# A change to a kernel

A Trainium2 kernel in raw Bass. Each change is traced through the code before it is run; then its result is given, and at the end why.

## The inputs

From the reference program:

~~~python
D_MODEL = 1024
BATCH = 1
SEQ = 512
DEPTH = 1
CHUNK = 64
MIX_WIDTH = D_MODEL
ATTN_WIDTH = MIX_WIDTH // 2
N_HEADS = 8
HEAD_DIM = ATTN_WIDTH // N_HEADS
POOL_WIDTH = MIX_WIDTH - ATTN_WIDTH
POOL_WINDOWS = (2, 4, 8, 16)
N_POOL_GROUPS = len(POOL_WINDOWS)
POOL_GROUP = POOL_WIDTH // N_POOL_GROUPS
IN_WIDTH = 3 * ATTN_WIDTH + N_HEADS + POOL_WIDTH
D_FF = -(-(8 * D_MODEL) // (3 * 256)) * 256
Q_BLOCK = 128
EPS = 1e-6
DEPTH_2 = 2
ROPE_THETA = 500000.0
NORM_EPS = 1e-6
N_MIXERS = 2
DA_HEADS = 8
DA_HEAD_DIM = D_MODEL // (2 * DA_HEADS)
DA_ROT = DA_HEAD_DIM // 4
MLA_HEADS = 16
MLA_Q_RANK = 384
MLA_KV_RANK = 256
MLA_NOPE = 64
MLA_ROPE = 32
MLA_V = 64
FFN_HIDDEN = 2816
CONV_WIDTH = 3
N_DA_LAYERS = (DEPTH_2 + N_MIXERS - 1) // N_MIXERS
N_MLA_LAYERS = DEPTH_2 // N_MIXERS
_drawn_inputs = setup_inputs
def setup_inputs(seed=0):
    out = dict(first_inputs(seed))
    for name, value in second_inputs(seed + 1).items():
        if name != "x":
            out[name + "_2"] = value
    return out
def setup_inputs(seed=0):
    import zlib
    import numpy as np
    out = dict(_drawn_inputs(seed))
    spreads = {}
    factors = {'attn_norm_g_2': 4.182,
     'ffn_norm_g_2': 6.633,
     'da_lam_q1_2': 8.0,
     'da_subln_g_2': 7.915,
     'mla_q_norm_g_2': 21.463,
     'mla_kv_norm_g_2': 23.728,
     'ffn_conv_b_2': 6.418,
     'final_norm_g_2': 32.286}
    for name, (base, spread) in spreads.items():
        noise = np.random.default_rng([zlib.crc32(name.encode()), seed]).standard_normal(out[name].shape)
        drawn = base * np.exp(spread * noise) if base else spread * noise
        out[name] = __import__('jax').numpy.asarray(drawn.astype(out[name].dtype))
    for name, factor in factors.items():
        out[name] = (out[name] * factor).astype(out[name].dtype)
    return out
~~~

## The kernel

This version passes the check below. Parts that the changes do not touch are left out, as marked.

~~~python
from contextlib import ExitStack
import concourse.bass as bass
from concourse import mybir
P = 128
S = 512
D = 1024
SLOT = 1024
FW = 528
EPS = 1e-6
PARTS = (range(0, 4), range(4, 8), range(8, 11))
BIG = float(2.0 ** 100)
F32 = mybir.dt.float32
# ... lines 13 to 27 left out
NT, NFS, NB, NRAW, NSP = 41, 9, 8, 2, 3
STN = 8
# ... lines 30 to 57 left out
        self.kind = kind
        for name, value in fields.items():
            object.__setattr__(self, name, value)
class Group:
    done = turned = two = False
# ... lines 63 to 66 left out
        self.i, self.free, self.ready = i, [], []
class Ring:
# ... lines 69 to 74 left out
    def put(self, s, *done):
        s.free = list(done)
        self.fr.append(s)
# ... lines 78 to 84 left out
def counts(items):
    out = []
    for x in items:
        if isinstance(x, list):
            out += counts(x)
        elif x is not None:
            out.append(x)
    return out
# ... lines 93 to 100 left out
def takes(kind, eng, f):
# ... lines 102 to 107 left out
    if eng == "pe":
# ... lines 109 to 112 left out
        if kind == "gemm_t":
# ... lines 114 to 129 left out
    if eng == "act":
        if kind in ("hi", "square"):
            return act(width_of(f["src"]), 0 if isinstance(f["scale"], float) else 1)
# ... lines 133 to 141 left out
    if eng == "dve":
        if kind == "lo":
            n = width_of(f["src"])
            return dve(n) if f["scale"] is None else 1.45 * dve(n) if f["from_x"] else 1.1 * dve(n)
# ... lines 146 to 159 left out
def build(nc, a, out):
    with ExitStack() as ctx:
# ... lines 162 to 169 left out
        R = sb("R", [P, NT, S], F32R)
        KT = sb("KT", [P, 16, S], F32R)
# ... lines 172 to 175 left out
        CN = sb("CN", [P, C_END], F32)
        VEC = sb("VEC", [P, V_END], F32)
        SM = sb("SM", [P, 672], F32)
        BK = [ctx.enter_context(nc.psum_tensor(f"bk{i}", [P, S], F32)) for i in range(NB)]
# ... lines 180 to 191 left out
        def emit(kind, **fields):
# ... lines 193 to 197 left out
            steps.append(Step(kind, fields))
# ... lines 199 to 204 left out
        def emit(kind, **fields):
# ... lines 206 to 216 left out
                        tiled[0] = kind == "pair"
# ... lines 218 to 220 left out
            steps.append(st)
            return st
        def step(kind, **fields):
            return kind, fields
# ... lines 225 to 233 left out
        def spawn(gen, rank=1):
            serial[0] += 1
            strands.append(Strand(gen, (rank, serial[0])))
            return strands[-1]
        def run():
            while strands:
# ... lines 240 to 250 left out
                for s in strands:
                    if s.next is not None:
                        eng = next(iter(SIGNALS[s.next[0]]))
                        can.append((begins(eng, s.next[1].get("after", ())), eng, s))
# ... lines 255 to 268 left out
        taken = {"gemm": 0, "one": 0}
        cap = {"gemm": NB, "one": 4, "kept": 0}
        def bank(use="one"):
# ... lines 272 to 277 left out
        def put_bank(b, *done):
            taken[b.use] -= 1
            banks.put(b, *done)
# ... lines 281 to 290 left out
        def fill(pair, n=0):
# ... lines 292 to 296 left out
        def ticket():
            t = Group()
            queue.append(t)
            return t
        def fill_by(t, pairs):
            while queue[0] is not t:
                yield None
            for p in pairs:
# ... lines 305 to 309 left out
        def halves(dst_h, dst_l, src, after, scale=None, free=(), from_x=False):
            hi = yield step("hi", dst=dst_h, src=src, scale=1.0 if scale is None else scale, after=counts([*after, *free]))
            lo = yield step("lo", dst=dst_l, src=src, high=dst_h, scale=scale, from_x=from_x, after=[hi.act])
            return lo.dve
        def split_pair(pair, src, after, scale=None, rows=slice(0, P), from_x=False):
            h, l = pair.h, pair.l
            lo = yield from halves(R[rows, h.i, :], R[rows, l.i, :], src, after, scale, h.free + l.free, from_x)
# ... lines 317 to 319 left out
        def chunk(nk, width, *pieces):
            chunks.append((nk, width, pieces))
        def wap(w, r0, nk, c0, cw):
            return w[r0:r0 + nk * P, c0:c0 + cw].rearrange("(t p) c -> p t c", p=P)
        w_in, w_out = a["w_in"][0], a["w_out"][0]
        w_gate, w_up, w_down = a["w_gate"][0], a["w_up"][0], a["w_down"][0]
        qkv, da_o = a["da_w_qkv_2"][0], a["da_w_o_2"][0]
        m_in, uq, ukv, m_o = a["mla_w_in_2"][0], a["mla_w_uq_2"][0], a["mla_w_ukv_2"][0], a["mla_w_o_2"][0]
        up2, dn2 = a["ffn_w_up_2"], a["ffn_w_down_2"]
        def plan_qk(w, g, qo, ko, nks=(2, 2, 2, 2)):
            k = 0
            for n in nks:
                chunk(n, 512, (0, wap(w, k * P, n, qo + g * 256, 256)), (256, wap(w, k * P, n, ko + g * 256, 256)))
                k += n
        def plan_v(w, g, vo, extra):
            if extra:
                for k, n in ((0, 3), (3, 3), (6, 2)):
                    chunk(n, 264, (0, wap(w, k * P, n, vo + g * 256, 256)), (256, wap(w, k * P, n, extra, 8)))
            else:
                for k in (0, 4):
                    chunk(4, 256, (0, wap(w, k * P, 4, vo + g * 256, 256)))
        def plan_rows(w, r0, nk, cs=(0, 512)):
            for c in cs:
                for k in range(0, nk, 2):
                    chunk(2, 512, (0, wap(w, r0 + k * P, 2, c, 512)))
        def plan_last_rows(w, r0):
            for k in (0, 1):
                chunk(1, 1024, (0, wap(w, r0 + k * P, 1, 0, 1024)))
        def plan_ffn(part, pieces, down, kept=False):
            for fb in PARTS[part]:
                for k in range(0, 8, 2):
                    chunk(2, 512, *[(256 * n, wap(w, k * P, 2, o + 256 * fb, 256)) for n, (w, o) in enumerate(pieces)])
            if kept:
                for k in range(0, 2 * len(PARTS[part]), 2):
                    for c in (0, 512):
                        chunk(2, 512, (0, wap(down, PARTS[part][0] * 256 + k * P, 2, c, 512)))
            else:
                plan_rows(down, PARTS[part][0] * 256, 2 * len(PARTS[part]))
        for g in (0, 1):
            plan_qk(w_in, g, 0, 512, (2, 2, 2, 2) if g else (1, 1, 2, 2, 2))
            plan_v(w_in, g, 1024, 1536 if g == 0 else 0)
        for k in range(0, 8, 2):
            chunk(2, 512, (0, wap(w_in, k * P, 2, 1544, 512)))
        plan_rows(w_out, 0, 2)
        plan_rows(w_out, 256, 2, (0,))
        chunk(4, 128, (0, a["w_pool"][0].rearrange("g c d -> c g d")))
        plan_rows(w_out, 256, 2, (512,))
        plan_rows(w_out, 512, 4)
        for part in range(len(PARTS)):
# ... lines 369 to 375 stand in the diff
        for part in range(len(PARTS)):
            plan_ffn(part, ((up2[0], 0), (up2[0], 2816)), dn2[0])
        for k in range(0, 8, 2):
            chunk(2, 384, (0, wap(m_in, k * P, 2, 0, 384)))
        for k, n in ((0, 3), (3, 3), (6, 2)):
            chunk(n, 288, (0, wap(m_in, k * P, n, 384, 288)))
        for g in range(4):
            chunk(2, 384, (0, wap(uq, 0, 2, g * 384, 384)))
            chunk(1, 384, (0, wap(uq, 256, 1, g * 384, 384)))
            chunk(2, 512, (0, wap(ukv, 0, 2, g * 512, 512)))
            if g == 2:
                plan_rows(m_o, 0, 2)
        for g in (1, 2):
            plan_rows(m_o, g * 256, 2)
        plan_last_rows(m_o, 768)
        for part in range(len(PARTS)):
            plan_ffn(part, ((up2[1], 0), (up2[1], 2816)), dn2[1], part == len(PARTS) - 1)
        landed, lands, w_split, w_low, w_used = [], {}, {}, {}, {}
        kept = len(chunks) - 2 * len(PARTS[-1])
        def home(n):
# ... lines 396 to 398 left out
            pairs = [KT[:, 2 * q:2 * q + 2, :].rearrange("p a c -> p (a c)") for q in range(8)]
            pairs += [PT[:, x, y * SLOT:y * SLOT + SLOT] for x in (0, 1) for y in (0, 1)]
            return pairs[j], pairs[len(PARTS[-1]) * 2 + j]
        raw_cnt = [0] * NRAW
        for n, (nk, width, pieces) in enumerate(chunks):
            raw_cnt[n % NRAW] += 16 * len(pieces)
            landed.append(raw_cnt[n % NRAW])
# ... lines 406 to 434 left out
        def gemm_f(X, nk_total, nm, evict, m0=0):
            bk, k = [None] * nm, 0
            while k < nk_total:
                n, nk, split = yield from weights()
                xs = [X[k + j] for j in range(nk)]
                while any(x.ready is None for x in xs):
# ... lines 441 to 451 left out
        def gemm_t(X, nk_total, width, evict):
            bk, k = [None] * 4, 0
            while k < nk_total:
                n, nk, split = yield from weights()
                xs = [X[k + j] for j in range(nk)]
                while any(x.ready is None for x in xs):
                    yield None
                for t in range(4):
                    if bk[t] is None:
                        bk[t] = yield from bank("gemm")
                    st = yield step("gemm_t", n=n, t=t, bank=bk[t].i, width=width, xs=[(x.h.i, x.l.i) for x in xs], start=k == 0,
                                    stop=k + nk == nk_total, after=counts([split, *[x.ready for x in xs], *(bk[t].free if k == 0 else [])]))
                    if t == 3:
                        w_used[n] = st.pe
                    if k + nk == nk_total:
                        spawn(evict(t, bk[t], st.pe))
                k += nk
# ... lines 469 to 477 left out
        class Norm:
            rooted = spread = b = None
            shut, uses, squared, late = False, 0, None, False
            def __init__(self, g=0, split=True, cols=None, sq_cols=None, bc=True, inv_d=1.0 / D, scaled=False):
# ... lines 482 to 485 left out
                self.X = [Pair() for _ in range(8)] if split else []
# ... lines 487 to 493 left out
            def make(self, f):
                yield from fill(self.X[f])
                sc = self.cols[:, f:f + 1] if self.cols is not None else col(self.g + f)
                yield from split_pair(self.X[f], XT[:, f, :], x_done[f], sc, from_x=True)
            def square(self, f, which):
                sc = 1.0 if which == 0 else self.sq_cols[:, f:f + 1]
                while self.late and any(x.ready is None for x in self.X):
                    yield None
                s = yield from fslot()
                sq = yield step("square", dst=FS[:, s.i, 0:S], src=XT[:, f, :], scale=sc, after=counts([x_done[f], s.free]))
# ... lines 504 to 515 left out
            def total(self):
# ... lines 517 to 526 left out
                o, rooted = yield from root(BK[bk.i][:, 0:4], 4, r.inv_d, [st.pe])
                if n == 2:
                    q = small(8)
                    st = yield step("both_in", q=q, r=o, x=BK[bk.i][:, 4:8], after=[rooted])
                    put_bank(bk, st.dve)
# ... lines 532 to 534 left out
                    r.rooted = st.dve
                else:
                    put_bank(bk, rooted)
                    r.r = r.r1 = o
                    if r.scaled:
                        r.r8 = small(4)
                        st = yield step("eighth", dst=r.r8, src=o, after=[rooted])
                        rooted = st.dve
                    r.rooted = rooted
# ... lines 544 to 546 left out
                st = yield step("over", bank=bk.i, r=r.r1, after=counts([bk.free, r.rooted]))
# ... lines 548 to 551 left out
                put_bank(bk, st.act)
# ... lines 553 to 560 left out
            def free_x(self, *done):
                for pair in self.X:
                    drop(pair, *done)
        x_done = [[] for _ in range(8)]
        def add_x(nxt=None):
            def ev(m, bk, done):
                st = yield step("add", m=m, bank=bk.i, after=counts([done, x_done[m]]))
                x_done[m] = [st.dve]
                put_bank(bk, st.dve)
# ... lines 570 to 572 left out
        def residual(O, nk, nxt=None):
            for c in (0, 1):
                yield from gemm_f(O, nk, 4, add_x(nxt), m0=4 * c)
            for pair in O:
                drop(pair, newest_use())
        def last_residual(O, nxt):
            ws, add = [], add_x(nxt)
            for ms in (range(6), range(6, 8)):
                bk = {}
                for k in (0, 1):
                    if len(ws) == k:
                        ws.append((yield from weights()))
                    n, _, split = ws[k]
                    while O[k].ready is None:
                        yield None
                    for m in ms:
                        if k == 0:
                            bk[m] = yield from bank("gemm")
                        st = yield step("gemm_f", n=n, m=m, bank=bk[m].i, xs=[(O[k].h.i, O[k].l.i)], start=k == 0, stop=k == 1,
                                        after=counts([split, O[k].ready, *(bk[m].free if k == 0 else [])]))
# ... lines 593 to 596 left out
            for pair in O:
# ... lines 598 to 616 left out
        N = Norm(g=V_N1)
        flags = Group()
        flags.consts = flags.vec = flags.conv = False
        def warm():
# ... lines 621 to 625 left out
            put_bank(b, st.pe)
        def x_in(f):
# ... lines 628 to 631 left out
            if f < 4:
                tok_free.append(turned.pe)
# ... lines 634 to 638 left out
            yield from fill(N.X[f])
            cut = yield from split_pair(N.X[f], BK[b.i][:, :], [turned.pe], col(V_N1 + f))
            spawn(x_copy(f, b, cut))
        def x_copy(f, b, cut):
            st = yield step("x_copy_a" if f % 2 else "x_copy_v", f=f, bank=b.i, after=[cut])
            x_done[f] = [st.act if f % 2 else st.dve]
            put_bank(b, *x_done[f])
            cap["one"] = 4
            N.feed(f, made=True)
        def vectors(lo, hi):
            b = yield from bank()
            st = yield step("vec", bank=b.i, src=FS[0:hi, stg[0].i, 0:P], lo=lo, hi=hi, after=counts([b.free, (s_n1 if lo == 0 else s_st, 16 if lo == 0 else 128)]))
            put_bank(b, st.act)
            flags.vec = True
        def constants():
            while any(x.ready is None for x in N.X):
# ... lines 655 to 661 left out
            put_bank(b, st.act)
# ... lines 663 to 666 left out
        cap["one"] = 3
# ... lines 668 to 676 left out
        def turn_heads(c0, width, n, after, ups, put):
            b = yield from bank()
            st = yield step("heads", bank=b.i, c0=c0 + n * width, width=width, after=counts([b.free, after]))
            ups.append(st.pe)
            done = yield from put(n, BK[b.i], st.pe)
            put_bank(b, *done)
# ... lines 683 to 703 left out
        def paired(groups, kind, lag, bundles):
            gated = kind == "fg"
            pairs = [(G, h) for G in groups for h in (0, 1)]
            heads = [(n, c) for n in range(len(pairs)) for c in ((0, 1) if gated else (0,))]
            order = [(n, spec) for n in range(len(pairs)) for spec in bundles]
# ... lines 709 to 711 left out
            def key_rows(n):
                G, h = pairs[n]
# ... lines 714 to 716 left out
                st = yield step("key_row", dst=R[:, ck.i, :], src=G.ck, pair=G.p0 + h, after=counts([ck.free, G.ck_done]))
                ck.ready = [st.act]
                G.ckh[h] = ck
            def bundle(m):
                n, spec = order[m]
                G, h = pairs[n]
# ... lines 723 to 728 left out
                q, kidx, parts, bs = G.Q[h], G.kbase + 4 * h, [], []
                for group in spec:
                    two = []
                    for c in (0, 1):
                        b = yield from bank()
                        two.append(b)
                    bs.append(two)
                    o = 0
                    for i in group:
                        parts.append((i, o, [b.i for b in two]))
                        o += (i + 1) * P
                gate, more = (None, []) if ck is None else ((G.cq.i, ck.i), [ck.ready, G.cq.ready])
                st = yield step("pair", parts=parts, q=(q.h.i, q.l.i), kidx=kidx, gate=gate,
                                after=counts([*[b.free for two in bs for b in two], q.ready, kready[kidx], *more]))
# ... lines 743 to 750 left out
                for group, two in zip(spec, bs):
                    for c, b in enumerate(two):
                        spawn(one_bank(n, group, c, b, st.pe))
            def one_bank(n, group, c, b, scored):
# ... lines 755 to 766 left out
                put_bank(b, ex.act)
            def softmax_two(n, i):
                G, h = pairs[n]
                u, nk = 4 * n + i, (i + 1) * P
                while any(x not in state.units or None in state.units[x].p_done for x in range(u - i, u + 1)):
# ... lines 772 to 792 left out
            def turn_p(place, head, i, p, done):
# ... lines 794 to 804 left out
                put_bank(b, lo)
                state.halves[head, i] = lo
            def values(head):
                n, c = heads[head]
                G, h = pairs[n]
                while state.headed < head or any((head, i) not in state.halves for i in range(4)) or G.vready is None:
                    yield None
                odd, pair = head % 2, G.O[h]
# ... lines 813 to 815 left out
                ready = counts([b.free, [state.halves[head, i] for i in range(4)], G.vready])
                if G.two:
                    st = yield step("value_two", bank=b.i, odd=odd, vs=two_columns(G, 2 * h + c), after=ready)
                else:
                    vs = [(G.V[j // 2].h.i, G.V[j // 2].l.i, (j % 2) * 256 + h * P) for j in range(4)]
# ... lines 821 to 824 left out
                if not G.left:
# ... lines 826 to 828 left out
                    for v in G.V:
# ... lines 830 to 834 left out
            for n in range(len(pairs)):
# ... lines 836 to 849 left out
        def two_columns(G, head):
            return [((G.V[j // 2].h, G.V[j // 2].l)[j % 2].i, head * P) for j in range(4)]
        def half_out(G, pair, odd, b, done):
            rows = slice(64 * odd, 64 * odd + 64)
            h, l = R[rows, pair.h.i, :], R[rows, pair.l.i, :]
            s = yield from fslot()
            rest = FS[64:128, s.i, 0:S]
            hi = yield step("hi", dst=h, src=BK[b.i][0:64, :], scale=1.0, after=counts([done, pair.h.free, pair.l.free]))
            st = yield step("o_rest", dst=rest, src=BK[b.i][0:64, :], high=h, after=counts([hi.act, s.free]))
            st = yield step("o_both", dst=l, src=BK[b.i][64:128, :], rest=rest, after=[st.dve])
            lo = st.dve
            put_bank(b, lo)
            fsl.put(s, lo)
            pair.half.append(lo)
# ... lines 864 to 867 left out
        def normed_out(G, pair, b, done, ez, squared_z):
            ev, sq = (yield from fslot()), (yield from fslot())
            squared = yield step("o_sq", dst=FS[:, sq.i, 0:S], bank=b.i, after=counts([done, sq.free]))
            copied = yield step("o_copy", dst=FS[:, ev.i, 0:S], bank=b.i, scale=G.subg, after=counts([done, ev.free]))
            put_bank(b, squared.act, copied.act)
# ... lines 873 to 877 left out
            put_bank(b2, st.dve)
            r, rooted = yield from root_of(v, 4, st.dve)
            b3 = yield from bank()
            st = yield step("over", bank=b3.i, r=r, after=counts([b3.free, rooted]))
            t1 = yield step("o_scale", dst=FS[:, ev.i, 0:S], bank=b3.i, after=[st.pe, copied.act])
            put_bank(b3, t1.dve)
# ... lines 884 to 887 left out
        def attention(groups, lag):
# ... lines 889 to 894 left out
            def unit(u):
                G, h, i = units[u]
                nk, o, two = (i + 1) * P, u % STN * 8, u // 8
                while (state.scored < u or u > state.turned + lag or not (G.turned and flags.consts and h < G.heads)
                       or two > 1 and two - 2 not in state.inverse):
                    yield None
                nm, z = ST[:, o:o + 1], zs[two % 2][:, u % 8:u % 8 + 1]
                b = yield from bank()
                q, kidx = G.Q[h], G.kbase + 2 * h
# ... lines 904 to 910 left out
                ex = yield step("exp", dst=FS[:, p.i, 0:nk], src=BK[b.i][:, 0:nk], bias=nm, z=z,
                                after=counts([mx.dve, p.free, state.inverse.get(two - 2)]))
                exped[u] = ex.act
                put_bank(b, ex.act)
# ... lines 915 to 925 left out
                put_bank(b, lo)
                state.halves[u] = lo
            def inverse(two):
                mine = range(8 * two, 8 * two + 8)
                while any(u not in exped for u in mine) or two > 1 and two - 2 not in state.wide:
                    yield None
                before = state.wide[two - 2][1] if two > 1 else None
                st = yield step("z_inverse", z=zs[two % 2], rz=rzs[two % 2], after=counts([[exped[u] for u in mine], before]))
                state.inverse[two] = st.dve
                s = yield from fslot()
                st = yield step("z_wide", dst=FS[:, s.i, 0:S], rz=rzs[two % 2], after=counts([st.dve, s.free]))
                state.wide[two] = (s, st.pool)
            def values(n):
                G, h, _ = units[4 * n]
                us = range(4 * n, 4 * n + 4)
                while state.headed < n or any(u not in state.halves for u in us) or G.vready is None:
                    yield None
                odd, pair, two = h % 2, G.O[h // 2], n // 2
                b = yield from bank()
                st = yield step("value_two", bank=b.i, odd=odd, vs=two_columns(G, h), after=counts([b.free, [state.halves[u] for u in us], G.vready]))
                ptfree[odd] = [st.pe]
                state.headed = n + 1
                if h == 3:
# ... lines 949 to 951 left out
                    for v in G.V:
# ... lines 953 to 958 left out
                both = yield step("o_sum", dst=FS[rows, s.i, 0:S], src=BK[b.i][0:64, :], after=[low.act])
                put_bank(b, both.dve)
                state.summed[n] = both.dve
                if not odd:
                    return
                while n - 1 not in state.summed or two not in state.wide or pair.h is None:
                    yield None
                b = yield from bank()
                wide, widened = state.wide[two]
# ... lines 968 to 970 left out
                put_bank(b, st.dve)
# ... lines 972 to 983 left out
        def evict_v(G, t, src, done, r, view):
            while G.V[t // 2].h is None:
                yield None
            h, l = G.V[t // 2].h, G.V[t // 2].l
            if G.two:
                own = (h, l)[t % 2]
                sides = R[:, own.i, :].rearrange("p (h x c) -> p h x c", x=2, c=64)
                dh, dl, free = sides[:, :, 0, :], sides[:, :, 1, :], own.free
                src = src if view else src.rearrange("p (h c) -> p h c", c=64)
            else:
                o, free = (t % 2) * 256, h.free + l.free
                dh, dl = R[:, h.i, o:o + 256], R[:, l.i, o:o + 256]
                if view:
                    dh, dl = (d.rearrange("p (h c) -> p h c", c=64) for d in (dh, dl))
            lo = yield from halves(dh, dl, src, [done], r[:, t:t + 1], free)
            G.vr.append(lo)
            if len(G.vr) == 4:
                G.vready = G.vr
            return lo
        def new_group(G, nq):
            G.kbase = 8 * (kset[0] % 2)
            kset[0] += 1
            G.Q, G.V, G.O = [Pair() for _ in range(nq)], [Pair(), Pair()], [Pair(), Pair()]
            G.vready, G.vr, G.toks, G.cut, G.ups, G.split, G.valued = None, [], [], [], [], 0, False
            for p in G.O:
                p.half = []
        def in_line(*lists):
            for pairs in lists:
# ... lines 1012 to 1019 stand in the diff
                    yield None
                s = yield from fslot()
                st = yield step("scaled", dst=FS[:, s.i, 0:S], bank=bk.i, bc=N.bc, after=counts([done, N.spread, s.free]))
                N.used(st.dve)
                put_bank(bk, st.dve)
                if m < 2:
                    lo = yield from split_pair(G.Q[m], FS[:, s.i, 0:S], [st.dve], 0.125)
                else:
                    i = G.kbase + 4 * (m - 2)
                    lo = yield from halves(KT[:, i, :], KT[:, i + 1, :], FS[:, s.i, 0:S], [st.dve], None, [kfree[i + x] for x in range(4)])
                    kready[i] = [lo]
                fsl.put(s, lo)
                G.split += 1
                G.turned = G.split == 4
            def ev_qk(t, bk, done):
                free = tok_free if prior is A1 else prior.ups
                while N.rooted is None or len(free) < 4:
                    yield None
                st = yield step("tok_qk", t=t, bank=bk.i, rq=N.r8[:, t:t + 1], rk=N.r[:, t:t + 1],
                                after=counts([done, free, N.rooted]))
                G.toks.append(st.act)
                put_bank(bk, st.act)
# ... lines 1042 to 1054 left out
            def turn_q(n):
                while G.Q[n].h is None:
                    yield None
                yield from turn_heads(0, P, n, G.cut, G.ups, q_tiles(P, G.Q))
                G.split += 1
                G.turned = G.split == 4
            def turn_k(n):
                while before and not before.valued:
                    yield None
                yield from turn_heads(256, P, n, G.cut, G.ups, k_pair(G.kbase))
                G.split += 1
                G.turned = G.split == 4
            if kind == "fg":
                yield from gemm_f(N.X, 8, 4, ev_turned)
            else:
                spawn(turn_in())
                yield from gemm_t(N.X, 8, 512, ev_qk)
            extra = kind == "fg" and g == 0
            def ev_v(t, bk, done):
                while N.rooted is None:
                    yield None
                res = []
                if extra:
                    st = yield step("tok_f", dst=G.flog[:, t * 8:t * 8 + 8], src=BK[bk.i][:, 256:264], r=N.r[:, t:t + 1],
                                    after=counts([done, N.rooted]))
                    res.append(st.act)
# ... lines 1081 to 1089 stand in the diff
        A0.gated = A1.gated = False
        A0.two = A1.two = True
        A0.tflog, A0.flog = [], None
        FG = Group()
        def gates():
            bf = small(8)
            emit("bf_load", dst=bf)
            landing(s_c, 30000.0)
            while any(x.ready is None for x in N.X):
                yield None
            tri = yield from fslot()
            emit("tri_load", dst=FS[:, tri.i, 0:S], after=counts(tri.free))
            landing(s_tri, 40000.0)
            while len(A0.tflog) < 4:
                yield None
            lx = yield from fslot()
            zero = yield step("gate_zero", dst=FS[:, lx.i, 0:S], after=counts(lx.free))
            z, e1 = (small(32) for _ in range(2))
            st = yield step("gate_in", z=z, e1=e1, flog=A0.flog, bf=bf, after=[*A0.tflog, (s_c, 16)])
            st = yield step("gate_exp", e1=e1, after=[st.dve])
            st = yield step("gate_log", dst=FS[:, lx.i, 0:S], z=z, e1=e1, after=[st.act, zero.pool])
# ... lines 1111 to 1115 left out
            put_bank(b, cut)
# ... lines 1117 to 1120 left out
            st = yield step("gate_rows", c=C_GATE, t=t, h=R[:, c.h.i, :], l=R[:, c.l.i, :], dst=R[:, cq.i, :],
                            after=counts([cut, st.pe, cq.free]))
            cq.ready = [st.dve]
            st = yield step("gate_rows", c=C_GATE + 3, t=ckf, h=R[:, c.h.i, :], l=R[:, c.l.i, :], dst=ckf, after=counts(FG.ckf.free))
# ... lines 1125 to 1136 left out
        def ev_pool(N):
            def ev(m, bk, done):
# ... lines 1139 to 1144 left out
                put_bank(bk, st.dve)
# ... lines 1146 to 1177 left out
        def mixed(m, b, done):
            yield from fill(MX[m])
            lo = yield from split_pair(MX[m], BK[b.i][:, :], [done], col(V_PS + m))
            put_bank(b, lo)
# ... lines 1182 to 1184 left out
        def ffn(N, value, nxt):
            for part in range(len(PARTS)):
                Gt = []
                for fb in PARTS[part]:
                    pairs = [Pair(), Pair()]
                    Gt += pairs
                    yield from gemm_f(N.X, 8, 4, value(fb, {}, N, pairs))
# ... lines 1192 to 1214 left out
        def value_plain(fb, keep, N, pairs):
            def ev(m, bk, done):
# ... lines 1217 to 1220 left out
                put_bank(bk, st.dve)
                yield from glu(m, keep, s, st.dve, pairs[m % 2])
            return ev
        def value_conv(layer):
            def value(fb, keep, N, pairs):
                def ev(m, bk, done):
# ... lines 1227 to 1231 left out
                    put_bank(bk, st.dve)
                    st = yield step("tap2", dst=FS[:, s.i, 0:S], src=FS[:, u.i, 0:S], scale=col(ct + 88), bias=col(ct + 132),
# ... lines 1234 to 1237 left out
                    yield from glu(m, keep, s, st.dve, pairs[m % 2])
                return ev
            return value
        Gs = [Group() for _ in range(4)]
        for G in Gs:
# ... lines 1243 to 1250 left out
        def lam_sums():
# ... lines 1252 to 1259 left out
            for G in Gs:
# ... lines 1261 to 1263 left out
        lat.rooted = None
        CX = [Pair() for _ in range(5)]
        Ms = [Group() for _ in range(4)]
        for G in Ms:
            G.two = True
        def ev_lat(NM, c0, width):
            def ev(t, bk, done):
                while NM.rooted is None or len(Gs[3].ups) < 4:
                    yield None
                st = yield step("tok_lat", t=t, c0=c0, width=width, bank=bk.i, r=NM.r[:, t:t + 1],
                                after=counts([done, Gs[3].ups, NM.rooted]))
                lat.toks.append(st.act)
                put_bank(bk, st.act)
            return ev
        def turn_lat(f):
# ... lines 1279 to 1284 left out
            lat.ups.append(st.pe)
            lo = yield from split_pair(CX[f], BK[b.i][:, :], [st.pe], col(V_QN + f))
            put_bank(b, lo)
# ... lines 1288 to 1299 left out
        def latents():
# ... lines 1301 to 1304 left out
            r, rooted = yield from root(ssq[:, 0:8], 8, 1.0 / 384, [st.dve])
            lat.rkv, lat.rqs = r[:, 4:8], rqs
            st = yield step("q_root", dst=rqs, src=r[:, 0:4], after=[rooted])
            lat.rooted = st.dve
        def kpe():
# ... lines 1310 to 1320 left out
            lat.ups.append(st.pe)
# ... lines 1322 to 1325 left out
            put_bank(b, lo)
# ... lines 1327 to 1332 left out
        for G in Ms:
            G.kups = []
        def mla_group(G, g, prior, before):
            new_group(G, 4)
            G.heads, G.turned = 0, True
            G.tq, G.tk, G.qups, G.rope = [], [], [], None
            in_line(G.V, G.O, *[[q] for q in G.Q])
            def free(part):
                while lat.rooted is None or len(lat.ups) < 6 or prior and len(prior.qups if part == "q" else prior.kups) < 4:
                    yield None
                return [lat.ups, lat.squared] if prior is None else prior.qups if part == "q" else prior.kups
            def ev_q(t, bk, done):
                after = yield from free("q")
                st = yield step("tok_q", t=t, bank=bk.i, r=lat.rqs[:, t:t + 1], after=counts([done, after, lat.rooted]))
                G.tq.append(st.act)
                put_bank(bk, st.act)
            def ev_kv(t, bk, done):
                bv = BK[bk.i][:, :].rearrange("p (h c) -> p h c", c=128)
                after = yield from free("k")
                st = yield step("tok_k", t=t, src=bv[:, :, 0:64], r=lat.rkv[:, t:t + 1], after=counts([done, after, lat.rooted]))
                G.tk.append(st.act)
                lo = yield from evict_v(G, t, bv[:, :, 64:128], done, lat.rkv, True)
                put_bank(bk, st.act, lo)
# ... lines 1356 to 1377 left out
            def turn_q(n):
                while G.rope is None or G.Q[n].h is None or len(G.qups) < n or len(G.kups) < n + 1:
                    yield None
                yield from turn_heads(0, 100, n, G.rope, G.qups, q_tiles(100, G.Q))
# ... lines 1382 to 1388 left out
            yield from gemm_t(CX[0:3], 3, 384, ev_q)
            yield from gemm_t(CX[3:5], 2, 512, ev_kv)
            if g == 2:
                yield from till(before)
                yield from residual(before.O, 2)
# ... lines 1394 to 1506 left out
        def block_out(t, bs, xs, gb):
# ... lines 1508 to 1518 left out
            r, rooted = yield from root_of(v, 1, st.dve)
# ... lines 1520 to 1591 left out
        def tensor_program(e):
# ... lines 1593 to 1599 left out
            for st in steps:
# ... lines 1601 to 1625 left out
                elif k == "mix":
# ... lines 1627 to 1629 left out
                    three(BK[st.bank][:, :], wh, wl, R[:, st.x[0], :], R[:, st.x[1], :], True, True).then_inc(on["mix_pe"], 1)
                elif k == "warm":
                    for done in st.after:
                        w.wait_ge(*done)
                    e.matmul(BK[st.bank][:, :], R[:, st.i, 0:P], R[:, st.i, :], start=True, stop=True).then_inc(on["warm_pe"], 1)
# ... lines 1635 to 1640 left out
                elif k == "vec":
                    for done in st.after:
                        w.wait_ge(*done)
                    turn(BK[st.bank][:, 0:st.hi], st.src, CN[0:st.hi, C_ID:C_ID + st.hi]).then_inc(on["vec_pe"], 1)
# ... lines 1645 to 1689 left out
                elif k == "pair":
# ... lines 1691 to 1693 left out
                    for i, o, bs in st.parts:
                        nk, q = (i + 1) * P, slice(i * P, i * P + P)
                        two = [(r, BK[b][:, o:o + nk]) for r, b in zip(sides, bs)]
# ... lines 1697 to 1748 left out
        def vector_program(e):
# ... lines 1750 to 1752 left out
            for st in steps:
                k = st.kind
                if k == "wlo":
                    nk, width, _ = chunks[st.n]
                    r, m = st.n % NRAW, nk * width
                    high, low = home(st.n)
                    for done in st.after:
                        w.wait_ge(*done)
                    e.tensor_tensor(low, RAW[:, r, 0:m], high.bitcast(F32), ALU.subtract).then_inc(on["wlo_dve"], 1)
                elif k == "lo":
                    for done in st.after:
                        w.wait_ge(*done)
                    high = st.high.bitcast(F32)
                    if st.scale is None:
                        e.tensor_tensor(st.dst, st.src, high, ALU.subtract).then_inc(on["lo_dve"], 1)
                    else:
                        times_add(st.dst, st.src, st.scale, high, ALU.mult, ALU.subtract).then_inc(on["lo_dve"], 1)
# ... lines 1770 to 1816 left out
                elif k == "max":
                    for done in st.after:
                        w.wait_ge(*done)
                    e.tensor_reduce(st.dst, st.src, AX.X, ALU.max, negate=True).then_inc(on["max_dve"], 1)
# ... lines 1821 to 1842 left out
                elif k == "o_rest":
                    for done in st.after:
                        w.wait_ge(*done)
                    e.tensor_tensor(st.dst, st.src, st.high.bitcast(F32), ALU.subtract).then_inc(on["o_rest_dve"], 1)
# ... lines 1847 to 1873 left out
                elif k == "gate_rows":
                    for done in st.after:
                        w.wait_ge(*done)
                    high, low, other = (CN[:, st.c + n:st.c + n + 1] for n in range(3))
                    e.tensor_scalar(st.t, st.l.bitcast(F32), low, other, ALU.mult, ALU.add).then_inc(on["gate_rows_dve"], 1)
                    w.wait_ge(on["gate_rows_dve"], st.dve0 + 1)
                    times_add(st.dst, st.h.bitcast(F32), high, st.t, ALU.mult, ALU.add).then_inc(on["gate_rows_dve"], 1)
# ... lines 1881 to 1946 left out
        def scalar_program(e):
# ... lines 1948 to 1954 left out
            for at_step, st in enumerate(steps):
# ... lines 1956 to 1963 left out
                elif k == "hi":
                    for done in st.after:
                        w.wait_ge(*done)
                    e.activation(st.dst, st.src, ACT.Copy, scale=st.scale).then_inc(on["hi_act"], 1)
# ... lines 1968 to 1971 left out
                elif k == "vec":
                    w.wait_ge(*st.pe)
                    e.activation(VEC[:, st.lo:st.hi], BK[st.bank][:, st.lo:st.hi], ACT.Copy).then_inc(on["vec_act"], 1)
# ... lines 1975 to 1983 left out
                elif k == "square":
                    for done in st.after:
                        w.wait_ge(*done)
                    e.activation(st.dst, st.src, ACT.Square, scale=st.scale).then_inc(on["square_act"], 1)
                elif k == "root_exp":
# ... lines 1989 to 1992 left out
                    e.activation(st.y, st.l, ACT.Exp, scale=-0.5).then_inc(on["root_exp_act"], 1)
# ... lines 1994 to 2001 left out
                elif k == "out_root":
                    for done in st.after:
                        w.wait_ge(*done)
                    e.activation(st.dst, st.dst, ACT.Copy, scale=st.r).then_inc(on["out_root_act"], 1)
# ... lines 2006 to 2009 left out
                elif k == "tok_qk":
# ... lines 2011 to 2013 left out
                    e.activation(TOK[:, st.t, 256:512], BK[st.bank][:, 256:512], ACT.Copy, scale=st.rk).then_inc(on["tok_qk_act"], 1)
                elif k == "tok_q":
# ... lines 2016 to 2019 left out
                    e.activation(dst, src, ACT.Copy, scale=st.r).then_inc(on["tok_q_act"], 1)
                elif k == "tok_k":
# ... lines 2022 to 2024 left out
                    e.activation(dst, st.src, ACT.Copy, scale=st.r).then_inc(on["tok_k_act"], 1)
                elif k == "tok_lat":
# ... lines 2027 to 2029 left out
                    e.activation(dst, BK[st.bank][:, 0:st.width], ACT.Copy, scale=st.r).then_inc(on["tok_lat_act"], 1)
                elif k == "tok_f":
                    for done in st.after:
                        w.wait_ge(*done)
                    e.activation(st.dst, st.src, ACT.Copy, scale=st.r).then_inc(on["tok_f_act"], 1)
                elif k == "key_row":
# ... lines 2036 to 2038 left out
                    e.activation(st.dst, st.src, ACT.Copy, scale=sel).then_inc(on["key_row_act"], 1)
                elif k == "exp":
                    for done in st.after:
                        w.wait_ge(*done)
                    e.activation(st.dst, st.src, ACT.Exp, scale=1.0, bias=st.bias, accum_out=st.z).then_inc(on["exp_act"], 1)
# ... lines 2044 to 2047 left out
                elif k == "o_copy":
                    for done in st.after:
                        w.wait_ge(*done)
                    e.activation(st.dst, BK[st.bank][:, :], ACT.Copy, scale=st.scale).then_inc(on["o_copy_act"], 1)
# ... lines 2052 to 2055 left out
                elif k == "gate_exp":
                    for done in st.after:
                        w.wait_ge(*done)
                    e.activation(st.e1, st.e1, ACT.Exp, scale=-1.0).then_inc(on["gate_exp_act"], 1)
# ... lines 2060 to 2067 left out
                elif k == "tap2":
                    for done in st.after:
                        w.wait_ge(*done)
                    e.activation(st.dst, st.src, ACT.Identity, scale=st.scale, bias=st.bias).then_inc(on["tap2_act"], 1)
# ... lines 2072 to 2085 left out
        def gpsimd_program(e):
            w = Engine(e)
            for st in steps:
                k = st.kind
                if k == "blank":
                    e.memset(R[:, st.i, :].bitcast(F32), 1.0).then_inc(on["blank_pool"], 1)
# ... lines 2092 to 2196 left out
~~~

## The check

Each version is built for the chip and then run in the instruction-level simulator with its race detector on. The run must end, and the outputs must be finite and agree with the reference within bounds. A version can fail by a data race, a semaphore race, a deadlock, NaN or inf, wrong values, a read of memory that it has not written, or a refusal by the build. The simulator fills memory that was never written with NaN and refuses most reads of bytes that still belong to an earlier tile.

## Change 1, to the kernel above

~~~diff
--- before.py
+++ after.py
@@ -369,7 +369,9 @@
             plan_ffn(part, ((w_gate, 0), (w_up, 0)), w_down)
         for g in range(4):
             plan_qk(qkv, g, 0, 1024)
-            plan_v(qkv, g, 2048, 0)
+            if g % 2 == 0:
+                for k in range(0, 8, 2):
+                    chunk(2, 512, (0, wap(qkv, k * P, 2, 2048 + g * 256, 512)))
         for g in (0, 1, 2):
             plan_rows(da_o, g * 256, 2)
         plan_last_rows(da_o, 768)
@@ -1012,8 +1014,15 @@
                 t = ticket()
                 spawn(fill_by(t, pairs), 0)
         def qkv_group(G, g, N, kind, spent, prior=None, before=None):
-            new_group(G, 2)
-            in_line(G.Q, G.V, G.O)
+            if kind == "fg":
+                new_group(G, 2)
+                in_line(G.Q, G.V, G.O)
+            elif g % 2 == 0:
+                new_group(G, 2)
+                new_group(Gs[g + 1], 2)
+                in_line(G.Q, G.V, Gs[g + 1].V, G.O)
+            else:
+                in_line(G.Q, G.O)
             def ev_turned(m, bk, done):
                 yield from N.use()
                 while m > 1 and before and not before.valued or m < 2 and G.Q[m].h is None:
@@ -1081,9 +1090,29 @@
                     G.tflog.append(st.act)
                 lo = yield from evict_v(G, t, BK[bk.i][:, 0:256], done, N.r, False)
                 put_bank(bk, lo, *res)
+            def ev_v_two(t, bk, done):
+                while N.rooted is None:
+                    yield None
+                both, o = (G, Gs[g + 1]), (t % 2) * 256
+                while any(x.V[t // 2].h is None for x in both):
+                    yield None
+                pairs, r = [x.V[t // 2] for x in both], N.r[:, t:t + 1]
+                for n, pair in enumerate(pairs):
+                    hi = yield step("hi", dst=R[:, pair.h.i, o:o + 256], src=BK[bk.i][:, 256 * n:256 * n + 256], scale=r,
+                                    after=counts([done, pair.h.free]))
+                for n, (x, pair) in enumerate(zip(both, pairs)):
+                    lo = yield step("lo", dst=R[:, pair.l.i, o:o + 256], src=BK[bk.i][:, 256 * n:256 * n + 256],
+                                    high=R[:, pair.h.i, o:o + 256], scale=r, from_x=False, after=counts([hi.act, pair.l.free]))
+                    x.vr.append(lo.dve)
+                    if len(x.vr) == 4:
+                        x.vready = x.vr
+                put_bank(bk, lo.dve)
             if extra:
                 G.flog, G.tflog = small(32), []
-            yield from gemm_t(N.X, 8, 264 if extra else 256, ev_v)
+            if kind == "fg":
+                yield from gemm_t(N.X, 8, 264 if extra else 256, ev_v)
+            elif g % 2 == 0:
+                yield from gemm_t(N.X, 8, 512, ev_v_two)
             if spent:
                 N.free_x(newest_use())
         A0, A1 = Group(), Group()
~~~

### Trace

1. The hunks in diff order.
   - Plan hunk: `plan_v(qkv, g, 2048, 0)`, two chunks of (4, 256) per group, becomes four chunks of (2, 512) for even g only, columns `2048 + g * 256` onward. It touches the RAW slots, the split weight slots and their counts.
   - `qkv_group` head: an even g now also runs `new_group(Gs[g + 1], 2)` and puts that group's V in the slot queue. An odd g queues only Q and O. It touches R slots, `kset` and group fields.
   - `ev_v_two` and the gemm call: one 512-wide `gemm_t` evicts V of two groups from one PSUM bank by two `hi` (ScalarE) and two `lo` (VectorE). Odd groups run no V gemm.

2. Do the planned chunks match the order in which they are consumed?
   - Plan: qk0 (4 chunks), V01 (4), qk1 (4), qk2 (4), V23 (4), qk3 (4).
   - Code: g=0 runs `gemm_t(N.X, 8, 512, ev_qk)`, then `ev_v_two`; g=1 runs only qk; g=2 runs both; g=3 only qk. The orders agree.
   - Each V gemm covers nk_total 8 with four chunks of nk 2, so k goes 0, 2, 4, 6.
   - Columns for g=0 are 2048..2559 and for g=2 2560..3071, the end of a 3072-wide qkv matrix.
   - A chunk holds 2*512 = 1024 elements, equal to `SLOT`.
   - The total is unchanged: formerly 4*2 = 8 V chunks, now 2*4 = 8. Later chunks keep their numbers, hence their `n % NRAW` slots, and `landed` is computed from the list. Closed.

3. Is the matmul output legal? Width 512 in fp32 is 2 KiB, one bank, the limit the Trainium skill's PSUM page sets for a matmul output. The qk gemm uses the same width through `gemm_t`. No second bank is touched.

4. Which V lands where? In bank t, columns 0..255 belong to group g and 256..511 to g+1, since the weight columns start at `2048 + g*256`.
   - `src=BK[bk.i][:, 256 * n:256 * n + 256]` with n=0 goes to `G.V[t // 2]`, n=1 to `Gs[g + 1].V[t // 2]`.
   - t=0: V[0], o=0. t=1: V[0], o=256. t=2: V[1], o=0. t=3: V[1], o=256.
   - The reader in `paired` takes `G.V[j // 2].h.i`, `(j % 2) * 256 + h * P`, the same layout. `Gs` are not marked `two` in the printed lines, and the new layout is the non-`two` branch of `evict_v`. Values are right.

5. Does the first `lo` wait for its own `hi`? After the first loop `hi` names the second step only, so both lows wait on `hi.act` of n=1.
   - Both steps increment `on["hi_act"]`, and the n=0 step is emitted earlier. With earlier count c, n=0 brings c+1 and n=1 at least c+2.
   - ScalarE is a strict FIFO by the Trainium skill's tensor-engine page, and the wait is on the increments of executed activations, so reaching the n=1 count includes the n=0 increment. If another strand's `hi` falls between, the target only rises.
   - The first `lo` is therefore ordered after both highs. Closed by `after=counts([hi.act, pair.l.free])`.

6. Are the slots' previous users waited for? `hi` writes `pair.h` after `pair.h.free`; `lo` writes `pair.l` after `pair.l.free`. `evict_v` joined both lists on `hi`; here each write waits for its own slot's list. `counts` flattens lists and keeps tuples, so `done` (a tuple) and `free` (a list) both pass. The while loop ensures `h` is filled for both groups; that `fill` gives h and l together lies in left-out lines, though `evict_v` rests on the same test of `h`.

7. Is the PSUM bank released too early? `put_bank(bk, lo.dve)` uses the last `lo`. That instruction waited for both highs, and the first `lo` increments the same `lo_dve` earlier on VectorE, also strict FIFO. All four readers are covered. ScalarE and VectorE could collide on this bank only if a low ran beside a high: both lows wait for the second high, so even the n=0 low does not overlap the n=1 high in the same bank. Had each low waited only for its own high, that collision would have existed; the shared wait closes it.

8. Is r ready? `while N.rooted is None` holds emission only; the new `hi` carries no wait on `N.rooted`. The removed path called `halves(..., [done], r[:, t:t + 1], free)`, also without it.
   - On ScalarE, `tok_qk` of the same group waits on `N.rooted`, and its strands are spawned earlier.
   - For V bank t the new strand also awaits slots of Gs[1], so it starts no earlier than the old one after its gemm. The ordering is no weaker here. Whether `root`'s last step is already ordered for ScalarE lies in left-out lines.

9. Readiness flags: `x.vr.append(lo.dve)` runs per group per t; after t=0..3 each has four entries and `x.vready = x.vr`. `new_group(Gs[g + 1], 2)` runs before that and an odd g no longer resets, so V and vr of g+1 survive. `kset` still advances in order 0, 1, 2, 3, so `kbase` alternates as before. `ups` of g+1 is empty until its own turns.

10. Can the slot queue starve? R has 41 slots. N.X takes 16; Q, V and O take 4 each per group.
    - g=0: 16 + Q0 4 + V0 4 + V1 4 + O0 4 = 32; g=1: Q1 and O1 make 40, as before.
    - O0..O2 remain until the residuals, planned after qk3.
    - g=2: when group 0's Q and V go, 32 are held (X 16, O0, O1, Q1, V1); Q2 and V2 give 40. V3 then needs Q1 back and O2 needs V1 back. Group 1 already has Q1, V1 and O1, so it can finish without them.
    - g=3: X 16 + O0..O2 12 + Q2, V2, V3 12 = 40; Q3 waits for Q2 and O3 for V2 or X. Group 2 has everything it needs, so it finishes.
    - No cycle over slots.

11. Can banks close a cycle? V23 banks stay held until V3 has slots, that is until Q1 goes, one group later than V2 formerly waited. Meanwhile qk3 may ask for four more "gemm" banks, while the scores of group 1 need "one" banks. If the gemms held all 8, the scores could not proceed. The old code had the same shape: V2 waited for group 0's slots with qk3 next. What reserves a bank is in left-out `bank` lines; the printed lines show no certain block.

12. X lifetime: V3 is computed in g=2, and `N.free_x(newest_use())` runs under `spent` after qk3, so X outlives every reader if `spent` marks the last group; the call is left out.

13. Weighing: layout, counts, chunk order and releases agree. The riskiest new access is the n=0 `lo` reading its high half while waiting on the n=1 count, closed by `hi.act` on one in-order counter. The remaining doubt is a bank hold-up while V3 waits for slots. The forecast is a pass, with deadlock the likeliest failure.

Verdict before the run: it passes the check (chance of passing: 77 in 100).

### Result

The version passed the check. It also gave the right result on a Trainium2 chip.

## Why change 1 passed

A near version failed with a data race:

~~~text
PsumBankConflict: PSUM bank conflict (core 0): Activation READ(bk3) and the earlier DVE READ(bk3) both use PSUM bank 3, partitions 0-31, and nothing orders them: the earlier instruction is DVE instruction #529 and engine Activation is only synchronized with DVE instructions through #520.
[cut]
~~~

From that version to this one:

~~~diff
--- before.py
+++ after.py
@@ -1094,7 +1094,18 @@
                 while N.rooted is None:
                     yield None
-                one = yield from evict_v(G, t, BK[bk.i][:, 0:256], done, N.r, False)
-                two = yield from evict_v(Gs[g + 1], t, BK[bk.i][:, 256:512], done, N.r, False)
-                put_bank(bk, one, two)
+                both, o = (G, Gs[g + 1]), (t % 2) * 256
+                while any(x.V[t // 2].h is None for x in both):
+                    yield None
+                pairs, r = [x.V[t // 2] for x in both], N.r[:, t:t + 1]
+                for n, pair in enumerate(pairs):
+                    hi = yield step("hi", dst=R[:, pair.h.i, o:o + 256], src=BK[bk.i][:, 256 * n:256 * n + 256], scale=r,
+                                    after=counts([done, pair.h.free]))
+                for n, (x, pair) in enumerate(zip(both, pairs)):
+                    lo = yield step("lo", dst=R[:, pair.l.i, o:o + 256], src=BK[bk.i][:, 256 * n:256 * n + 256],
+                                    high=R[:, pair.h.i, o:o + 256], scale=r, from_x=False, after=counts([hi.act, pair.l.free]))
+                    x.vr.append(lo.dve)
+                    if len(x.vr) == 4:
+                        x.vready = x.vr
+                put_bank(bk, lo.dve)
             if extra:
                 G.flog, G.tflog = small(32), []
~~~

The risky place is one PSUM bank read by two engines. In `ev_v_two` each bank holds V of two groups, read by two `hi` steps on ScalarE and two `lo` steps on VectorE. The rule, from the PSUM skill page and enforced by the message, is that two engines must not access one bank and quadrant at once, reads against reads included.

The new code emits both highs first. After that loop `hi` names the second one, and both lows carry `after=counts([hi.act, pair.l.free])`. Reaching that count takes the first high's increment too, so no low overlaps a high. `put_bank(bk, lo.dve)` then frees the bank on the last low, which covers the earlier reads.

The near version called `evict_v` twice in a row. The second call's high waited on `done` and the slots' `free` lists, never on the first call's low. The message does not name the steps; likely the Activation read of bk3 is that second high and DVE instruction #529 the first low, with Activation synchronized only through #520.

In the kernel before the change `evict_v` served each bank once, so its single low waited for its single high. In `ev_v` with `tok_f`, and in `ev_kv` with `tok_k`, the extra ScalarE read is emitted before that high, on the same queue.

The trace in hindsight. The forecast was right. Step 7 decided it, with step 5: both lows wait on the second high, and step 7 names the collision that a wait on each low's own high would leave. The near version's message shows that collision. 

The recounts hold: 8 V chunks before and after, 32 then 40 slots out of 41, four entries in each `vr`.

Step 8 (the order of `N.rooted` before the high), step 11 (the `bank` lines), step 12 (`spent`) and part of step 6 (`fill`) rested on left-out lines. The clean run settles those doubts for this build, the deadlock of step 11 among them; it does not show which unseen lines close them.

To carry over. When one PSUM bank is evicted in several pieces by ScalarE and VectorE, check that every read by one engine is ordered against every read by the other in the same quadrant, even at disjoint columns, not only each low half against its own high half.
